# A change to a kernel

A Trainium2 kernel in Tile for eight cores. Each change is traced through the code before it is run; then its result is given, and at the end why.

## The inputs

From the reference program:

~~~python
D_MODEL = 1024
BATCH = 1
SEQ = 1024
DEPTH = 1
CHUNK = 64
A_HEADS = 8
A_DK = 128
A_DV = 128
A_CONV = 4
A_W = A_HEADS * A_DV
B_HEADS = 16
B_DH = 64
B_W = B_HEADS * B_DH
B_PREV_CHUNKS = 8
B_MAX_REL = 256
B_REL_SIZE = CHUNK - 1 + B_MAX_REL + 1
D_FF = 2816
FFN_CONV = 3
N_BRANCHES = 2
IN_SPLITS = (3 * A_W, 4 * A_W, 4 * A_W + A_HEADS, 4 * A_W + 2 * A_HEADS,
             4 * A_W + 2 * A_HEADS + B_W, 4 * A_W + 2 * A_HEADS + 2 * B_W,
             4 * A_W + 2 * A_HEADS + 3 * B_W)
IN_COLS = 4 * A_W + 2 * A_HEADS + 3 * B_W + N_BRANCHES * D_MODEL
DEEPNORM_ALPHA = (2.0 * DEPTH) ** 0.25
DEEPNORM_BETA = (8.0 * DEPTH) ** -0.25
LN_EPS = 1e-5
RMS_EPS = 1e-6
L2_EPS = 1e-6
NEG_INF = -1e30
kernel_name = "hybrid_deltanet_bandattn_convffn_deepnorm_adaln"
~~~

The reference program's inputs, by name, type and shape, before any split over the cores:

~~~text
x: bfloat16 [1, 1024, 1024]
c: bfloat16 [1, 1024]
w_ada: bfloat16 [1, 1024, 6144]
b_ada: bfloat16 [1, 6144]
w_in: bfloat16 [1, 1024, 9232]
b_gate: bfloat16 [1, 2048]
conv_a: bfloat16 [1, 4, 3072]
a_log: bfloat16 [1, 8]
dt_bias: bfloat16 [1, 8]
norm_a: bfloat16 [1, 128]
rel_bias: bfloat16 [1, 16, 320]
w_branch_a: bfloat16 [1, 1024, 1024]
w_branch_b: bfloat16 [1, 1024, 1024]
w_o: bfloat16 [1, 1024, 1024]
ln1_g: bfloat16 [1, 1024]
ln1_b: bfloat16 [1, 1024]
w_up: bfloat16 [1, 1024, 5632]
conv_ffn: bfloat16 [1, 3, 5632]
b_conv_ffn: bfloat16 [1, 5632]
w_down: bfloat16 [1, 2816, 1024]
ln2_g: bfloat16 [1, 1024]
ln2_b: bfloat16 [1, 1024]
~~~

## The kernel

This version passes the check below. Parts that the changes do not touch are left out, as marked.

~~~python
import math
import numpy as np
import ml_dtypes
from contextlib import ExitStack
from concourse import mybir, bass
from concourse.libnrt import PhysicalAddress
from concourse.replica_groups import get_dma_mask_from_physical, logical_to_physical_core_id
BF = mybir.dt.bfloat16
F32 = mybir.dt.float32
AF = mybir.ActivationFunctionType
OP = mybir.AluOpType
RG = [list(range(8))]
ALL = ("core_a", "core_b", "hbm")
ALPHA2 = math.sqrt(2.0)
FT = (128, 128, 96)
def input_shard_spec():
    return {
        "rel_bias": (None, ALL, None),
        "a_log": (None, ALL),
        "dt_bias": (None, ALL),
    }
def _consts():
    p = np.arange(128)[:, None]
    f = np.arange(128)[None, :]
    xor = p ^ f
    cols = [(p == f).astype(np.float32)]
    for l in range(7):
        s = 1 << l
        cols.append(((xor >= s) & (xor < 2 * s) & (f > p)).astype(np.float32))
    cols.append(np.where(p < f, 0.0, -1e30).astype(np.float32))
    cols.append(np.where(p <= f, 0.0, -1e30).astype(np.float32))
# ... lines 32 to 44 stand in the diff
    es = ExitStack()
    with es:
        per = es.enter_context(tc.sbuf_pool(name="per", bufs=1))
        ms = ExitStack()
        mid = ms.enter_context(tc.sbuf_pool(name="mid", bufs=1))
        dram = es.enter_context(tc.tile_pool(name="dram", bufs=1, space=bass.MemoryType.DRAM))
        ps = es.enter_context(tc.psum_pool(name="ps", bufs=1))
        def pmm(name="mm", dt=F32):
            return ps.tile([128, 512 if dt == F32 else 1024], dt, name=name, tag="mm", bufs=3)
        def pdd(name="d", dt=F32):
            return ps.tile([128, 512 if dt == F32 else 1024], dt, name=name, tag="d", bufs=3)
        def pbig(name="s"):
            return ps.tile([128, 1024], F32, name=name, tag="s", bufs=1)
        vr1 = per.tile([16, 128], BF, name="vr1")
        SP.dma_start(out=vr1[0:8, :], in_=ins["c"][0].rearrange("(k p) -> k p", p=128))
        SP.dma_start(out=vr1[8:14, :], in_=ins["b_ada"][0].rearrange("(m n) -> m n", m=6)[:, bass.ds(pid * 128, 128)])
# ... lines 61 to 66 stand in the diff
            SP.dma_start(out=adaw[:, :, m, :], in_=wa_v[:, :, bass.ds(pid * 128 + m * 1024, 128)])
        xs = [per.tile([128, 4, 1024], BF, name="xs%d" % h, tag="slA%d" % h) for h in range(2)]
        x_v = ins["x"][0].rearrange("(b p) d -> p b d", p=128)
        for b in range(2):
            SP.dma_start(out=xs[0][:, 2 * b:2 * b + 2, :], in_=x_v[:, 2 * b:2 * b + 2, :])
        zero = per.tile([128, 128], BF, name="zero")
        V.memset(zero[:], 0.0)
        wps = ps.tile([128, 512], F32, name="wps", tag="s", bufs=1)
        def warm(n):
            for _ in range(n):
                mm(wps[:], zero[:], zero[:].unsqueeze(1).to_broadcast([128, 4, 128]), start=True, stop=True)
        warm(8)
        p_ = pdd("vt1p", BF)
        PE.transpose(p_[:, 0:14], vr1[0:14, :], idt[0:14, 0:14])
# ... lines 81 to 88 left out
        def ada(ms, name, gates=()):
            n = len(ms)
            pa = pdd("pa" + name)
            for i, m in enumerate(ms):
                for k in range(8):
                    mm(pa[:, i:i + 1], adaw[:, k, m, :], cT[:, k:k + 1], start=(k == 0), stop=(k == 7))
            my = per.tile([128, n], F32, name="my" + name)
            V.tensor_tensor(my[:], pa[:, 0:n], vc1[:, 8 + ms[0]:8 + ms[0] + n], OP.add)
            for i, m in enumerate(ms):
                if m in (1, 4):
                    V.tensor_scalar(my[:, i:i + 1], my[:, i:i + 1], 1.0, None, OP.add)
            for g_ in gates:
                V.tensor_copy(g_, my[0:1, 0:1])
            al_ = per.tile([128, 8, n], F32, name="all" + name)
            with tc.collective(replica_groups=RG, shared_outs=[al_[:]], sems=1) as cc:
                inc = cc.remote_dma_broadcast_einops(al_[:], my[:], remote_sem=cc.sems[0], repeat="R p f -> S p R f")
                cc.wait_inc(cc.sems[0], inc, acquire=[al_[:]])
            return al_
        wi_all = [per.tile([128, 4, 8, 128], BF, name="wi_all%d" % i, tag="slD%d" % i) for i in range(2)]
        mod1 = ada((0, 1), "a", [wi_all[0][0:1, 0, 0, 0:1]])
        wi_v = ins["w_in"][0].rearrange("(k p) n -> p k n", p=128)
        wi = {}
        def load_wi(nm, off):
# ... lines 112 to 144 stand in the diff
        SP.dma_start(out=wvb[:], in_=wi_v[:, :, bass.ds(pid * 128 + 6160, 128)])
        for nm, off in (("z", 3072), ("ga", 7184), ("gb", 8208)):
# ... lines 147 to 152 stand in the diff
        for nm in ("w_branch_a", "w_branch_b"):
            wbr[nm] = per.tile([128, 8, 1024], BF, name=nm, tag=nm)
            v_ = ins[nm][0].rearrange("(k p) n -> p k n", p=128)
            for h in range(2):
                SP.dma_start(out=wbr[nm][:, 4 * h:4 * h + 4, :], in_=v_[:, 4 * h:4 * h + 4, :])
        hT = per.tile([128, 8, 1024], BF, name="hT", tag="slB")
        warm(6)
        def make_hT(hf):
            for k2 in range(4):
                pt = pmm("xt", BF) if k2 % 2 == 0 else pdd("xt", BF)
                for kk in range(2):
                    for b in range(4):
                        PE.transpose(pt[:, kk * 512 + b * 128:kk * 512 + (b + 1) * 128], xs[hf][:, b, (2 * k2 + kk) * 128:(2 * k2 + kk + 1) * 128], ident)
                for kk in range(2):
                    k = 2 * k2 + kk
                    dst, src = hT[:, k, hf * 512:(hf + 1) * 512], pt[:, kk * 512:(kk + 1) * 512]
                    if k2 % 2 == 0:
                        V.tensor_scalar(dst, src, mod1[:, k, 1:2], mod1[:, k, 0:1], OP.mult, OP.add)
                    else:
                        A.activation(dst, src, AF.Identity, scale=mod1[:, k, 1:2], bias=mod1[:, k, 0:1])
        def projh(nm, h):
            p_ = pmm("pj" + nm)
            for k in range(8):
                mm(p_[:], wi[nm][:, k, :], hT[:, k, h * 512:(h + 1) * 512], start=(k == 0), stop=(k == 7))
            return p_
        def proj(nm):
            for h in range(2):
                yield h, projh(nm, h)
        pre = mid.tile([128, 1027], BF, name="pre", tag="pre", bufs=2)
        V.memset(pre[:, 0:3], 0.0)
        for h in range(2):
# ... lines 184 to 197 stand in the diff
            for h in range(2):
                p_ = pmm("cv" + nm)
                for j in range(4):
                    mm(p_[:], dgA[:, j * 3 + s, :], pre[:, j + h * 512:j + h * 512 + 512], start=(j == 0), stop=(j == 3))
                th = mid.tile([128, 512], F32, name="th", tag="thz", bufs=2)
                A.activation(th[:], p_[:], AF.Tanh, scale=0.5)
                V.scalar_tensor_tensor(y[:, h * 512:(h + 1) * 512], th[:], 1.0, p_[:], OP.add, OP.mult)
            raw[nm] = y
        def convproj(nm, s):
            pre = mid.tile([128, 1027], BF, name="pre", tag="pre", bufs=2)
            V.memset(pre[:, 0:3], 0.0)
            for h, p_ in proj(nm):
                A.copy(pre[:, 3 + h * 512:3 + (h + 1) * 512], p_[:])
            conv(nm, s, pre)
# ... lines 212 to 239 left out
        A.activation(s_(11), s_(10), AF.Tanh, scale=0.5)
# ... lines 241 to 246 left out
        pg = pdd("pg")
        mm(pg[:, 0:8], cf[:, 0, :], s_(13), start=True, stop=True)
        mm(pg[:, 8:16], cf[:, 1, :], s_(13), start=True, stop=True)
        V.tensor_copy(sm[:, 17:19, :], pg[:, 0:16].rearrange("p (a b) -> p a b", a=2))
        V.scalar_tensor_tensor(s_(20), s_(4), -0.5, s_(17), OP.mult, OP.subtract)
        V.scalar_tensor_tensor(s_(16), s_(4), -0.5, s_(17), OP.mult, OP.add)
        V.tensor_tensor(s_(16), s_(16), s_(5), OP.add)
        V.tensor_tensor(s_(19), s_(18), s_(20), OP.add)
        Lh = mid.tile([128, 3, 2, 8], BF, name="Lh")
        L2 = sm[:, 16:18, :]
        R2 = sm[:, 29:31, :]
        V.tensor_copy(Lh[:, 0], L2)
        V.tensor_tensor(R2, L2, Lh[:, 0], OP.subtract)
# ... lines 260 to 265 stand in the diff
        KQ = mid.tile([128, 8, 256], BF, name="KQ")
# ... lines 267 to 275 stand in the diff
            for c in range(4):
                rowb(pd, a, gg * 4 + c, c, c == 3)
            E = mid.tile([128, 4, 128], F32, name="E", tag="E", bufs=2)
            for c in range(4):
                n = gg * 4 + c
                A.activation(E[:, c, :], pd[:, c * 128:(c + 1) * 128], AF.Exp, bias=sm[:, 20, n:n + 1])
            return E
        idb4 = ident.unsqueeze(1).to_broadcast([128, 4, 128])
        NL = [per.tile([128, 7, 4, 128], BF, name="NL%d" % gg, tag="slA%d" % gg) for gg in range(2)]
        TT, T = [], []
        for gg in range(2):
            pG = pdd("pG")
            for c in range(4):
                n = gg * 4 + c
                kc = raw["k"][:, n * 128:(n + 1) * 128]
                mm(pG[:, c * 128:(c + 1) * 128], kc, kc, start=True, stop=True)
            E = decay(0, 8, gg)
            NAT = mid.tile([128, 4, 128], BF, name="NAT", tag="NAT", bufs=2)
            V.scalar_tensor_tensor(NAT[:].rearrange("p a b -> p (a b)"), pG[:], -1.0,
                                   E[:].rearrange("p a b -> p (a b)"), OP.mult, OP.mult)
            for l in range(7):
# ... lines 297 to 338 stand in the diff
        for h, p_ in proj("qb"):
            for hd in range(2):
                sl = slice(64 * hd, 64 * hd + 64)
                A.mul(qz[sl, hd, h * 512:(h + 1) * 512], p_[sl, :], 0.125)
        kB = mid.tile([128, 1024], BF, name="kB")
        for h, p_ in proj("kb"):
            A.copy(kB[:, h * 512:(h + 1) * 512], p_[:])
        vB = mid.tile([128, 8, 128], BF, name="vB")
        for b in range(8):
            p_ = pmm("pv")
            for k in range(8):
                mm(p_[:, 0:128], hT[:, k, b * 128:(b + 1) * 128], wvb[:, k, :], start=(k == 0), stop=(k == 7))
            A.copy(vB[:, b, :], p_[:, 0:128])
        zs = mid.tile([128, 1024], BF, name="zs")
        for h, p_ in proj("z"):
# ... lines 354 to 359 stand in the diff
                rowb(pd, 1, gg * 4 + c, c, True, True)
            eq = mid.tile([128, 512], F32, name="eq", tag="E", bufs=2)
            A.activation(eq[:], pd[:], AF.Exp)
            V.tensor_tensor(qeg[:, gg * 4:gg * 4 + 4, :].rearrange("p a b -> p (a b)"), raw["q"][:, gg * 512:(gg + 1) * 512], eq[:], OP.mult)
            E = decay(1, 9, gg)
            pG = pdd("pG")
            for c in range(4):
                n = gg * 4 + c
                mm(pG[:, c * 128:(c + 1) * 128], raw["k"][:, n * 128:(n + 1) * 128], raw["q"][:, n * 128:(n + 1) * 128], start=True, stop=True)
            V.tensor_tensor(KQ[:, gg * 4:gg * 4 + 4, 128:256], pG[:].rearrange("p (a b) -> p a b", a=4), E[:], OP.mult)
        sumsq("q", s_(31), 1.28e-4, 1.28e-4 * 4e-6)
        pk = pdd("pk", BF)
        for n in range(8):
            PE.transpose(pk[:, n * 128:(n + 1) * 128], raw["k"][:, n * 128:(n + 1) * 128], ident)
        pk3 = pk[:].rearrange("p (a b) -> p a b", a=8)
        V.tensor_tensor(VK[:, :, 128:256], pk3, bc(s_(24)), OP.mult)
        V.tensor_tensor(KQ[:, :, 0:128], pk3, bc(s_(27)), OP.mult)
        pv = pdd("pvt", BF)
# ... lines 378 to 421 stand in the diff
        for n2 in range(4):
            p_ = pdd("puw")
            for c in range(2):
                n = n2 * 2 + c
                mm(p_[:, c * 256:(c + 1) * 256], TT[n // 4][:, n % 4, :], VK[:, n, :], start=True, stop=True)
            A.copy(UW[:, n2 * 2:n2 * 2 + 2, :].rearrange("p a b -> p (a b)"), p_[:])
            p_ = pdd("pmq")
            for c in range(2):
                n = n2 * 2 + c
                mm(p_[:, c * 256:(c + 1) * 256], UW[:, n, 128:256], KQ[:, n, :], start=True, stop=True)
            p3 = p_[:].rearrange("p (a b) -> p a b", a=2)
            A.mul(NMT[:, n2 * 2:n2 * 2 + 2, :], p3[:, :, 0:128], -1.0)
            V.tensor_tensor(Q2[:, n2 * 2:n2 * 2 + 2, :], qeg[:, n2 * 2:n2 * 2 + 2, :], p3[:, :, 128:256], OP.subtract)
        Sb = mid.tile([128, 8, 128], BF, name="Sb", tag="rawq")
        Sf = mid.tile([128, 128], F32, name="Sf", tag="Sf", bufs=2)
# ... lines 437 to 440 left out
        for gg in range(2):
            po = pdd("po")
            for c in range(4):
                n = gg * 4 + c
                if n < 7:
# ... lines 446 to 448 left out
                    V.scalar_tensor_tensor(Sb[:, n + 1, :], Sf[:], sm[:, 26, n:n + 1], p_[:, 0:128], OP.mult, OP.add)
                    Sf2 = mid.tile([128, 128], F32, name="Sf", tag="Sf", bufs=2)
                    V.scalar_tensor_tensor(Sf2[:], Sf[:], sm[:, 26, n:n + 1], p_[:, 0:128], OP.mult, OP.add)
                    Sf = Sf2
                mm(po[:, c * 128:(c + 1) * 128], UW[:, n, 0:128], KQ[:, n, 128:256], start=True, stop=False)
                mm(po[:, c * 128:(c + 1) * 128], Sb[:, n, :], Q2[:, n, :], start=False, stop=True)
            A.activation(sqo[:, gg * 512:(gg + 1) * 512], po[:], AF.Square)
            V.tensor_tensor(osb[:, gg * 512:(gg + 1) * 512], po[:], zs[:, gg * 512:(gg + 1) * 512], OP.mult)
        pso = pdd("pso")
        for n in range(8):
            mm(pso[:, n:n + 1], sqo[:, n * 128:(n + 1) * 128], onesb[:, 0:1], start=True, stop=True)
        V.scalar_tensor_tensor(s_(31), pso[:, 0:8], 1.0 / 128, s_(31), OP.mult, OP.add)
        G.tensor_tensor(s_(31), s_(31), NH[:], OP.pow)
        rh = mid.tile([128, 2, 8], BF, name="rh")
        V.tensor_copy(rh[:, 0], s_(31))
# ... lines 464 to 470 stand in the diff
            for c in range(4):
                n = gg * 4 + c
                for i in range(2):
                    mm(p_[:, c * 128:(c + 1) * 128], rh[:, i, n:n + 1].to_broadcast([128, 128]), ident, start=(i == 0), stop=(i == 1))
            V.scalar_tensor_tensor(oaT[:, gg * 4:gg * 4 + 4, :].rearrange("p a b -> p (a b)"), osb[:, gg * 512:(gg + 1) * 512], nw2[:, 0:1], p_[:], OP.mult, OP.mult)
        def a2a(src, name):
            dst = per.tile(list(src.shape), BF, name=name)
            with tc.collective(replica_groups=RG, shared_outs=[dst[:]], sems=1) as cc:
                inc = cc.remote_dma_broadcast_einops(dst[:], src[:], remote_sem=cc.sems[0], rearrange="R p S f -> S p R f")
# ... lines 480 to 488 stand in the diff
            A.activation(th[:], p_[:], AF.Tanh, scale=0.5, bias=hb[:, gi:gi + 1])
            G.tensor_scalar(gsb[:, h * 4:h * 4 + 4, gi, :], th[:].rearrange("p (a b) -> p a b", a=4), 0.5, 0.5, OP.mult, OP.add)
        oB = mid.tile([128, 8, 128], BF, name="oB")
        mx = mid.tile([128, 16, 4], F32, name="mx")
        def unit(b, hd):
            nb = min(b, 4) + 1
            W = nb * 128
            k0 = (b - nb + 1) * 128
            j0 = 640 - W
            i_ = b * 2 + hd
            p_ = pbig("sc")
            for c0 in range(0, W, 512):
# ... lines 501 to 510 stand in the diff
                PE.transpose(pt[:, c * 128:(c + 1) * 128], Pm[:, c * 128:(c + 1) * 128], ident)
            PT = mid.tile([128, 640], BF, name="PT", tag="PT", bufs=2)
            V.tensor_copy(PT[:, 0:W], pt[:, 0:W])
            po_ = pmm("pPV")
            for c in range(nb):
                mm(po_[:, 0:64], PT[:, c * 128:(c + 1) * 128], vB[:, b - nb + 1 + c, 64 * hd:64 * hd + 64], start=(c == 0), stop=(c == nb - 1))
            A.mul(oB[:, b, 64 * hd:64 * hd + 64], po_[:, 0:64], mx[:, i_, 3:4])
        for b in range(8):
            for hd in range(2):
                unit(b, hd)
            if 1 <= b < 5:
                gate_half((b - 1) // 2, (b - 1) % 2)
            if b == 4:
                gR = per.tile([128, 8, 256], BF, name="gR")
                gsv = gsb[:].rearrange("p s g t -> p s (g t)")
                with tc.collective(replica_groups=RG, shared_outs=[gR[:]], sems=1) as cc:
                    inc = cc.remote_dma_broadcast_einops(gR[:], gsv, remote_sem=cc.sems[0], rearrange="R p S f -> S p R f")
                    cc.wait_inc(cc.sems[0], inc, acquire=[gR[:]])
        obT = mid.tile([128, 8, 128], BF, name="obT", tag="kB")
        pt = pmm("pob", BF)
        for b in range(8):
            PE.transpose(pt[:, b * 128:(b + 1) * 128], oB[:, b, :], ident)
        V.tensor_copy(obT[:].rearrange("p a b -> p (a b)"), pt[:])
        obR = a2a(obT, "obR")
        wd = [per.tile([128, 8, 1024], BF, name="wd0", tag="slB"), None, None]
        for h in range(2):
# ... lines 537 to 546 stand in the diff
        ms.close()
        p3 = es.enter_context(tc.sbuf_pool(name="p3", bufs=1, reuse_waits="tile"))
        lnr = p3.tile([128, 4, 1024], BF, name="lnr")
        wup = p3.tile([128, 8, 2, 352], BF, name="wup")
        wu_v = ins["w_up"][0].rearrange("(k p) n -> p k n", p=128)
        for g in range(2):
            SP.dma_start(out=wup[:, :, g, :], in_=wu_v[:, :, bass.ds(pid * 352 + g * 2816, 352)])
        for i, nm in enumerate(("ln1_g", "ln1_b", "ln2_g", "ln2_b")):
            SP.dma_start(out=lnr[:, i, :], in_=ins[nm][0:1, :].to_broadcast([128, 1024]))
        def fold(t):
            for r in range(8):
                w_ = wd[t][:, r, :] if t != 1 else wd[1][r // 4][:, r % 4, :]
                V.tensor_tensor(w_[0:FT[t]], w_[0:FT[t]], grow[0:FT[t], 1, :], OP.mult)
        mT = p3.tile([128, 8, 128], BF, name="mT")
        for jj in range(2):
            pp = []
            for nm, src in (("w_branch_a", oaR), ("w_branch_b", obR)):
                p_ = pdd("pbr") if nm == "w_branch_a" else pmm("pbr")
                for c in range(4):
                    j = jj * 4 + c
                    for r in range(8):
                        mm(p_[:, c * 128:(c + 1) * 128], wbr[nm][:, r, j * 128:(j + 1) * 128], src[:, r, :], start=(r == 0), stop=(r == 7))
                pp.append(p_)
            ta = p3.tile([128, 2, 4, 128], F32, name="ta", tag="ta", bufs=1)
            for gi in range(2):
                V.tensor_tensor(ta[:, gi], pp[gi][:].rearrange("p (a b) -> p a b", a=4), gR[:, jj * 4:jj * 4 + 4, gi * 128:(gi + 1) * 128], OP.mult)
            V.tensor_tensor(mT[:, jj * 4:jj * 4 + 4, :], ta[:, 0], ta[:, 1], OP.add)
# ... lines 574 to 596 left out
        for kk in range(2):
            pt = pmm("pxn", BF) if kk else pdd("pxn", BF)
# ... lines 599 to 601 left out
            for c in range(4):
                k = kk * 4 + c
                src = pt[:, c * 128:(c + 1) * 128].rearrange("p (a b) -> p a b", a=2)
# ... lines 605 to 609 left out
        with tc.collective(replica_groups=RG, shared_outs=[h_[:] for h_ in h2R], sems=2) as cc:
            incs = [cc.remote_dma_broadcast_einops(h2R[hf][:], h2[:, hf].rearrange("p k t -> p (k t)"), remote_sem=cc.sems[hf], repeat="R p f -> S p R f")
                    for hf in range(2)]
            for hf in range(2):
                cc.wait_inc(cc.sems[hf], incs[hf], acquire=[h2R[hf][:]])
# ... lines 615 to 622 left out
        up = []
# ... lines 624 to 627 left out
        def up_tile(hf, t):
            M = FT[t]
            for g in range(2):
                p_ = pmm("pup") if g else pdd("pup")
                for k in range(8):
                    mm(p_[0:M, :], wup[:, k, g, t * 128:t * 128 + M], h2R[hf][:, :, k * 64:(k + 1) * 64], start=(k == 0), stop=(k == 7))
                dst = up[g * 3 + t][0:M, 2:1026].rearrange("m (r h t) -> m r h t", r=8, h=2)[:, :, hf, :]
                src = p_[0:M, :].rearrange("m (r t) -> m r t", r=8)
                if g == 0:
                    A.copy(dst, src)
                else:
                    V.tensor_copy(dst, src)
        for t in range(3):
            up_tile(0, t)
        aR = []
        for t in range(3):
            up_tile(1, t)
            M = FT[t]
            at = p3.tile([128, 8, 128], BF, name="at%d" % t)
# ... lines 647 to 667 stand in the diff
            mm(py[h][:], ident, x1[:, sl], start=True, stop=False)
        for t in range(3):
            M = FT[t]
            for h in range(2):
                sl = slice(h * 512, (h + 1) * 512)
                for r in range(8):
                    w_ = wd[t][:, r, :] if t != 1 else wd[1][r // 4][:, r % 4, :]
                    mm(py[h][:], aR[t][0:M, r, :], w_[0:M, sl], start=False, stop=(t == 2 and r == 7))
        mv = lnstats(py, "2")
        yo = p3.tile([128, 1024], BF, name="yo")
        yf = p3.tile([128, 1024], F32, name="yf", tag="ta")
        for h in range(2):
            sl = slice(h * 512, (h + 1) * 512)
            V.scalar_tensor_tensor(yf[:, sl], py[h][:], mv[:, 0:1], lnr[:, 2, sl], OP.subtract, OP.mult)
# ... lines 682 to 697 stand in the diff
~~~

## The check

Each version is built for the chip and then run in the instruction-level simulator with its race detector on. The run must end, and the outputs must be finite and agree with the reference within bounds. A version can fail by a data race, a semaphore race, a deadlock, NaN or inf, wrong values, a read of memory that it has not written, or a refusal by the build. The simulator fills memory that was never written with NaN and refuses most reads of bytes that still belong to an earlier tile. Tile gives a tile its slot at its first write; tiles of one tag take their slots in the order in which the code first writes them, while other ready work may be reordered; a deadlock over slots is found when the kernel is built.

## Change 1, to the kernel above

~~~diff
--- before.py
+++ after.py
@@ -32,13 +32,15 @@
     cols.append((p + f == 127).astype(np.float32))
     cb = np.concatenate(cols, axis=1).astype(ml_dtypes.bfloat16)
     cf = np.concatenate([(p <= f).astype(np.float32), np.ones((128, 128), np.float32)], axis=1).astype(np.float32)
-    return cb, cf
+    cs = (np.arange(48)[:, None] % 16 == np.arange(16)[None, :]).astype(ml_dtypes.bfloat16)
+    return cb, cf, cs
 def kernel(tc, ins, outs):
     nc = tc.nc
     out = outs[0]
     PE, V, A, G, SP = nc.tensor, nc.vector, nc.scalar, nc.gpsimd, nc.sync
     mm = PE.matmul
-    cb_np, cf_np = _consts()
+    cb_np, cf_np, cs_np = _consts()
+    cs_d = nc.inline_tensor(cs_np, name="const_s")
     cb_d = nc.inline_tensor(cb_np, name="const_b")
     cf_d = nc.inline_tensor(cf_np, name="const_f")
     pid = nc.sync.partition_id()
@@ -61,6 +63,11 @@
         idt = per.tile([128, 128], BF, name="idt")
         SP.dma_start(out=idt[:], in_=cb_d[:, 0:128])
         ident = idt[:]
+        al = per.tile([128, 2], BF, name="al")
+        SP.dma_start(out=al[:, 0:1], in_=ins["a_log"][0].rearrange("(a b) -> a b", b=1).to_broadcast([128, 1]))
+        SP.dma_start(out=al[:, 1:2], in_=ins["dt_bias"][0].rearrange("(a b) -> a b", b=1).to_broadcast([128, 1]))
+        rel = per.tile([2, 320], BF, name="rel")
+        SP.dma_start(out=rel[:], in_=ins["rel_bias"][0])
         adaw = per.tile([128, 8, 6, 128], BF, name="adaw", tag="slC")
         wa_v = ins["w_ada"][0].rearrange("(k p) n -> p k n", p=128)
         for m in (0, 1):
@@ -112,33 +119,29 @@
             wi[nm] = wi_all[len(wi) // 4][:, len(wi) % 4]
             SP.dma_start(out=wi[nm], in_=wi_v[:, :, bass.ds(pid * 128 + off, 128)])
         load_wi("k", 1024)
-        vr = per.tile([128, 128], BF, name="vr")
+        vca = per.tile([12, 128], BF, name="vca")
+        vr = per.tile([32, 128], BF, name="vr")
         V.memset(vr[:], 0.0)
-        SP.dma_start(out=vr[30:42, :], in_=ins["conv_a"][0].rearrange("j (s n) -> j s n", s=3)[:, :, bass.ds(pid * 128, 128)])
+        SP.dma_start(out=vca[:], in_=ins["conv_a"][0].rearrange("j (s n) -> j s n", s=3)[:, :, bass.ds(pid * 128, 128)])
         for b in range(2):
             SP.dma_start(out=xs[1][:, 2 * b:2 * b + 2, :], in_=x_v[:, 4 + 2 * b:6 + 2 * b, :])
         wba = per.tile([128, 8, 2], BF, name="wba")
         for j in range(2):
             SP.dma_start(out=wba[:, :, j:j + 1], in_=wi_v[:, :, bass.ds(pid + 4096 + 8 * j, 1)])
-        al = per.tile([128, 2], BF, name="al")
-        SP.dma_start(out=al[:, 0:1], in_=ins["a_log"][0].rearrange("(a b) -> a b", b=1).to_broadcast([128, 1]))
-        SP.dma_start(out=al[:, 1:2], in_=ins["dt_bias"][0].rearrange("(a b) -> a b", b=1).to_broadcast([128, 1]))
-        rel = per.tile([2, 320], BF, name="rel")
-        SP.dma_start(out=rel[:], in_=ins["rel_bias"][0])
-        SP.dma_start(out=vr[14:22, :], in_=ins["ln1_g"][0].rearrange("(k p) -> k p", p=128))
-        SP.dma_start(out=vr[22:30, :], in_=ins["ln1_b"][0].rearrange("(k p) -> k p", p=128))
-        SP.dma_start(out=vr[42:43, :], in_=ins["norm_a"][:, :])
-        SP.dma_start(out=vr[43:45, :], in_=ins["b_gate"][0].rearrange("(m n) -> m n", m=2)[:, bass.ds(pid * 128, 128)])
-        for t in range(3):
-            SP.dma_start(out=vr[45 + 6 * t:51 + 6 * t, 0:FT[t]],
-                         in_=ins["conv_ffn"][0].rearrange("j (g n) -> j g n", g=2)[:, :, bass.ds(pid * 352 + 128 * t, FT[t])])
-            SP.dma_start(out=vr[63 + 2 * t:65 + 2 * t, 0:FT[t]],
-                         in_=ins["b_conv_ffn"][0].rearrange("(g n) -> g n", g=2)[:, bass.ds(pid * 352 + 128 * t, FT[t])])
         load_wi("q", 0)
         cb = per.tile([128, 11, 128], BF, name="cb")
         SP.dma_start(out=cb[:], in_=cb_d[:, :].rearrange("p (a b) -> p a b", a=11))
         cf = per.tile([128, 2, 128], F32, name="cf")
         SP.dma_start(out=cf[:], in_=cf_d[:, :].rearrange("p (a b) -> p a b", a=2))
+        SP.dma_start(out=vr[0:8, :], in_=ins["ln1_g"][0].rearrange("(k p) -> k p", p=128))
+        SP.dma_start(out=vr[8:16, :], in_=ins["ln1_b"][0].rearrange("(k p) -> k p", p=128))
+        SP.dma_start(out=vr[16:17, :], in_=ins["norm_a"][:, :])
+        SP.dma_start(out=vr[17:19, :], in_=ins["b_gate"][0].rearrange("(m n) -> m n", m=2)[:, bass.ds(pid * 128, 128)])
+        vrf = per.tile([8, 352], BF, name="vrf")
+        SP.dma_start(out=vrf[0:6, :], in_=ins["conv_ffn"][0].rearrange("j (g n) -> j g n", g=2)[:, :, bass.ds(pid * 352, 352)])
+        SP.dma_start(out=vrf[6:8, :], in_=ins["b_conv_ffn"][0].rearrange("(g n) -> g n", g=2)[:, bass.ds(pid * 352, 352)])
+        cs = per.tile([48, 16], BF, name="cs")
+        SP.dma_start(out=cs[:], in_=cs_d[:, :])
         for nm, off in (("v", 2048), ("qb", 4112), ("kb", 5136)):
             load_wi(nm, off)
         wvb = per.tile([128, 8, 128], BF, name="wvb")
@@ -147,6 +150,20 @@
             load_wi(nm, off)
         for m in (2, 3, 4, 5):
             SP.dma_start(out=adaw[:, :, m, :], in_=wa_v[:, :, bass.ds(pid * 128 + m * 1024, 128)])
+        ext = mid.tile([2, 768], BF, name="ext", tag="E", bufs=2)
+        V.tensor_copy(ext[:, 0:384], rel[:, 319:320].to_broadcast([2, 384]))
+        V.tensor_copy(ext[:, 383:703], rel[:, ::-1])
+        V.tensor_copy(ext[:, 702:768], rel[:, 0:1].to_broadcast([2, 66]))
+        extd = dram.tile([2, 768], BF, name="extd")
+        SP.dma_start(out=extd[:], in_=ext[:])
+        bias = mid.tile([128, 2, 640], BF, name="bias")
+        ebase = extd[:]
+        bfls = []
+        for h in range(2):
+            src = bass.AP(ebase.tensor, ebase.offset + h * 768, [[1, 128], [1, 640]])
+            bfl = mid.tile([128, 640], BF, name="bfl", tag="Pm", bufs=2)
+            bfls.append(bfl)
+            SP.dma_start(out=bfl[:], in_=src)
         xo = per.tile([128, 1024], BF, name="xo")
         SP.dma_start(out=xo[:], in_=ins["x"][0][bass.ds(pid * 128, 128), :])
         wbr = {}
@@ -184,14 +201,14 @@
             make_hT(h)
             A.copy(pre[:, 3 + h * 512:3 + (h + 1) * 512], projh("k", h)[:])
         pt = pdd("vtp", BF)
-        PE.transpose(pt[:, 0:128], vr[:], ident)
-        vc = per.tile([128, 72], F32, name="vc")
-        V.tensor_copy(vc[:], pt[:, 0:72])
+        PE.transpose(pt[:, 0:12], vca[:], idt[0:12, 0:12])
+        vcc = per.tile([128, 12], F32, name="vcc")
+        V.tensor_copy(vcc[:], pt[:, 0:12])
         dgA = per.tile([128, 12, 128], BF, name="dgA", tag="dg")
         for s_ in (1, 0, 2):
             for j in range(4):
                 i = j * 3 + s_
-                V.tensor_scalar(dgA[:, i, :], ident, vc[:, 30 + i:31 + i], None, OP.mult)
+                V.tensor_scalar(dgA[:, i, :], ident, vcc[:, i:i + 1], None, OP.mult)
         raw = {}
         def conv(nm, s, pre):
             y = mid.tile([128, 1024], BF, name="raw" + nm)
@@ -260,6 +277,10 @@
         V.tensor_copy(Lh[:, 1], R2)
         V.tensor_tensor(R2, R2, Lh[:, 1], OP.subtract)
         V.tensor_copy(Lh[:, 2], R2)
+        plt = pdd("plt", BF)
+        PE.transpose(plt[0:48, 0:128], Lh[:].rearrange("p a b c -> p (a b c)"), ident)
+        LT = mid.tile([48, 128], BF, name="LT")
+        V.tensor_copy(LT[:], plt[0:48, 0:128])
         A.activation(sm[:, 24:28, :], sm[:, 16:20, :], AF.Exp)
         V.tensor_scalar(s_(28), s_(8), 0.5, None, OP.mult)
         VK = mid.tile([128, 8, 256], BF, name="VK")
@@ -267,9 +288,8 @@
         qeg = mid.tile([128, 8, 128], BF, name="qeg")
         bc = lambda ap: ap.unsqueeze(2).to_broadcast([128, 8, 128])
         def rowb(p_, a, n, c, last, first=False):
-            for i in range(3):
-                mm(p_[:, c * 128:(c + 1) * 128], Lh[:, i, a, n:n + 1].to_broadcast([128, 128]), ident,
-                   start=first and i == 0, stop=last and i == 2, skip_group_check=True)
+            mm(p_[:, c * 128:(c + 1) * 128], cs[:, a * 8 + n:a * 8 + n + 1].to_broadcast([48, 128]), LT[:],
+               start=first, stop=last, skip_group_check=True)
         def decay(a, mask, gg):
             pd = pdd("pdA")
             mm(pd[:], ident, cb[:, mask, :].unsqueeze(1).to_broadcast([128, 4, 128]), start=True, stop=False, skip_group_check=True)
@@ -297,42 +317,67 @@
                 eng = V if l < 2 else G
                 eng.tensor_tensor(NL[gg][:, l], NAT[:], cb[:, 1 + l, :].unsqueeze(1).to_broadcast([128, 4, 128]), OP.mult)
                 if l == 0:
-                    tt = mid.tile([128, 4, 128], BF, name="TT", tag="TT", bufs=4)
+                    tt = mid.tile([128, 4, 128], BF, name="TT%d" % gg)
                     V.tensor_tensor(tt[:], NL[gg][:, 0], idb4, OP.add)
                     TT.append(tt)
         f4 = lambda t_: t_[:].rearrange("p a b -> p (a b)")
+        def half(ap, l, o):
+            return ap.rearrange("p (a t s) -> p a t s", t=2, s=1 << l)[:, :, o, :]
+        def half4(ap, l, o):
+            return ap.rearrange("p c (a t s) -> p (c a) t s", t=2, s=1 << l)[:, :, o, :]
+        def ps4(p_, l):
+            return p_[:, 0:256].rearrange("p (c s) -> p c s", s=1 << l)
         for gg in range(2):
             p_ = pdd("pT0", BF)
             for c in range(4):
                 PE.transpose(p_[:, c * 128:(c + 1) * 128], TT[gg][:, c, :], ident)
-            t_ = mid.tile([128, 4, 128], BF, name="T", tag="T", bufs=4)
+            t_ = mid.tile([128, 4, 128], BF, name="T%d" % gg)
             V.tensor_copy(f4(t_), p_[:, 0:512])
             T.append(t_)
+        idf = mid.tile([128, 4, 128], BF, name="idf")
+        V.tensor_copy(idf[:], idb4)
         for l in range(1, 7):
             for gg in range(2):
+                X = mid.tile([128, 4, 128], BF, name="X", tag="X", bufs=4)
+                V.tensor_copy(half4(X[:], l, 1), half4(idf[:], l, 1))
                 px = pdd("pX")
                 for c in range(4):
-                    mm(px[:, c * 128:(c + 1) * 128], NL[gg][:, l, c, :], T[gg][:, c, :], start=True, stop=True)
-                X = mid.tile([128, 4, 128], BF, name="X", tag="X", bufs=2)
-                V.tensor_tensor(X[:], px[:].rearrange("p (a b) -> p a b", a=4), idb4, OP.add)
+                    mm(px[:, c * 64:(c + 1) * 64], NL[gg][:, l, c, :], half(T[gg][:, c, :], l, 0), start=True, stop=True)
+                V.tensor_tensor(half4(X[:], l, 0), ps4(px, l), half4(idf[:], l, 0), OP.add)
                 if l < 6:
                     p_ = pdd("pT")
                     for c in range(4):
-                        mm(p_[:, c * 128:(c + 1) * 128], TT[gg][:, c, :], X[:, c, :], start=True, stop=True)
-                    t_ = mid.tile([128, 4, 128], BF, name="T", tag="T", bufs=4)
-                    A.copy(f4(t_), p_[:])
-                    T[gg] = t_
+                        mm(p_[:, c * 64:(c + 1) * 64], TT[gg][:, c, :], half(X[:, c, :], l, 0), start=True, stop=True)
+                    A.copy(half4(T[gg][:], l, 0), ps4(p_, l))
                 p_ = pdd("pTT")
                 for c in range(4):
-                    mm(p_[:, c * 128:(c + 1) * 128], X[:, c, :], TT[gg][:, c, :], start=True, stop=True)
-                tt = mid.tile([128, 4, 128], BF, name="TT", tag="TT", bufs=4)
+                    mm(p_[:, c * 64:(c + 1) * 64], X[:, c, :], half(TT[gg][:, c, :], l, 1), start=True, stop=True)
                 if gg == 0:
-                    V.tensor_copy(f4(tt), p_[:])
+                    V.tensor_copy(half4(TT[gg][:], l, 1), ps4(p_, l))
                 else:
-                    A.copy(f4(tt), p_[:])
-                TT[gg] = tt
+                    A.copy(half4(TT[gg][:], l, 1), ps4(p_, l))
+        pt = pdd("vtp", BF)
+        PE.transpose(pt[:, 0:32], vr[:], idt[0:32, 0:32])
+        for t in range(3):
+            PE.transpose(pt[0:FT[t], 32 + 8 * t:40 + 8 * t], vrf[:, t * 128:t * 128 + FT[t]], idt[0:8, 0:8])
+        vc = per.tile([128, 56], F32, name="vc")
+        V.tensor_copy(vc[:, 0:48], pt[:, 0:48])
+        V.tensor_copy(vc[0:96, 48:56], pt[0:96, 48:56])
         convproj("q", 0)
-        convproj("v", 2)
+        prev = mid.tile([128, 1027], BF, name="prev")
+        V.memset(prev[:, 0:3], 0.0)
+        for h, p_ in proj("v"):
+            A.copy(prev[:, 3 + h * 512:3 + (h + 1) * 512], p_[:])
+        raw["v"] = mid.tile([128, 1024], BF, name="rawv")
+        for h in range(2):
+            acc = mid.tile([128, 512], F32, name="acc", tag="acc", bufs=2)
+            tap = lambda j: prev[:, j + h * 512:j + h * 512 + 512]
+            G.tensor_scalar(acc[:], tap(3), vcc[:, 11:12], None, OP.mult)
+            for j in range(3):
+                G.scalar_tensor_tensor(acc[:], tap(j), vcc[:, j * 3 + 2:j * 3 + 3], acc[:], OP.mult, OP.add)
+            th = mid.tile([128, 512], F32, name="th", tag="thz", bufs=2)
+            A.activation(th[:], acc[:], AF.Tanh, scale=0.5)
+            V.scalar_tensor_tensor(raw["v"][:, h * 512:(h + 1) * 512], th[:], 1.0, acc[:], OP.add, OP.mult)
         qz = mid.tile([128, 2, 1024], BF, name="qz")
         G.memset(qz[64:128, 0, :], 0.0)
         G.memset(qz[0:64, 1, :], 0.0)
@@ -354,6 +399,19 @@
             th = mid.tile([128, 512], F32, name="thz", tag="thz", bufs=2)
             A.activation(th[:], p_[:], AF.Tanh, scale=0.5)
             V.scalar_tensor_tensor(zs[:, h * 512:(h + 1) * 512], th[:], 1.0, p_[:], OP.add, OP.mult)
+        for h in range(2):
+            p_ = pbig("pfl")
+            mm(p_[:, 0:512], cb[:, 10, :], bfls[h][:, 0:512], start=True, stop=True)
+            mm(p_[:, 512:640], cb[:, 10, :], bfls[h][:, 512:640], start=True, stop=True)
+            A.copy(bias[:, h, :], p_[:, 0:640])
+        V.memset(bias[0:64, :, 576:640], -1e30)
+        V.memset(bias[64:128, :, 0:64], -1e30)
+        mod2 = ada((2, 3, 4, 5), "b")
+        wd_v = ins["w_down"][0].rearrange("(R f) n -> f R n", f=352)
+        wbr["w_o"] = per.tile([128, 8, 1024], BF, name="w_o", tag="slC")
+        v_ = ins["w_o"][0].rearrange("(k p) n -> p k n", p=128)
+        for h in range(2):
+            SP.dma_start(out=wbr["w_o"][:, 4 * h:4 * h + 4, :], in_=v_[:, 4 * h:4 * h + 4, :])
         for gg in range(2):
             pd = pdd("pdQ")
             for c in range(4):
@@ -378,44 +436,6 @@
         for n in range(8):
             PE.transpose(pv[:, n * 128:(n + 1) * 128], raw["v"][:, n * 128:(n + 1) * 128], ident)
         V.tensor_tensor(VK[:, :, 0:128], pv[:].rearrange("p (a b) -> p a b", a=8), bc(s_(28)), OP.mult)
-        ext = mid.tile([2, 768], BF, name="ext", tag="E", bufs=2)
-        V.tensor_copy(ext[:, 0:384], rel[:, 319:320].to_broadcast([2, 384]))
-        V.tensor_copy(ext[:, 383:703], rel[:, ::-1])
-        V.tensor_copy(ext[:, 702:768], rel[:, 0:1].to_broadcast([2, 66]))
-        extd = dram.tile([2, 768], BF, name="extd")
-        G.dma_start(out=extd[:], in_=ext[:])
-        bias = mid.tile([128, 2, 640], BF, name="bias")
-        ebase = extd[:]
-        for h in range(2):
-            src = bass.AP(ebase.tensor, ebase.offset + h * 768, [[1, 128], [1, 640]])
-            bfl = mid.tile([128, 640], BF, name="bfl", tag="Pm", bufs=2)
-            G.dma_start(out=bfl[:], in_=src)
-            p_ = pbig("pfl")
-            mm(p_[:, 0:512], cb[:, 10, :], bfl[:, 0:512], start=True, stop=True)
-            mm(p_[:, 512:640], cb[:, 10, :], bfl[:, 512:640], start=True, stop=True)
-            A.copy(bias[:, h, :], p_[:, 0:640])
-        V.memset(bias[0:64, :, 576:640], -1e30)
-        V.memset(bias[64:128, :, 0:64], -1e30)
-        mod2 = ada((2, 3, 4, 5), "b")
-        wd_v = ins["w_down"][0].rearrange("(R f) n -> f R n", f=352)
-        wbr["w_o"] = per.tile([128, 8, 1024], BF, name="w_o", tag="slC")
-        v_ = ins["w_o"][0].rearrange("(k p) n -> p k n", p=128)
-        for h in range(2):
-            SP.dma_start(out=wbr["w_o"][:, 4 * h:4 * h + 4, :], in_=v_[:, 4 * h:4 * h + 4, :])
-        m2b = per.tile([128, 8, 2], BF, name="m2b")
-        V.tensor_scalar(m2b[:, :, 0], mod2[:, :, 0], 1.0 / math.sqrt(ALPHA2), None, OP.mult)
-        V.tensor_scalar(m2b[:, :, 1], mod2[:, :, 3], 1.0 / math.sqrt(ALPHA2), None, OP.mult)
-        grow = per.tile([128, 2, 1024], BF, name="grow")
-        for i in range(2):
-            for h in range(2):
-                p_ = pdd("pgr")
-                for c in range(4):
-                    mm(p_[:, c * 128:(c + 1) * 128], m2b[:, h * 4 + c, i:i + 1].to_broadcast([128, 128]), ident, start=True, stop=True)
-                A.copy(grow[:, i, h * 512:(h + 1) * 512], p_[:])
-        GB2 = per.tile([128, 2, 8], F32, name="GB2")
-        V.tensor_tensor(GB2[:, 0, :], vc[:, 14:22], mod2[:, :, 2], OP.mult)
-        V.tensor_tensor(GB2[:, 1, :], vc[:, 22:30], mod2[:, :, 2], OP.mult)
-        V.tensor_tensor(GB2[:, 1, :], GB2[:, 1, :], mod2[:, :, 1], OP.add)
         UW = mid.tile([128, 8, 256], BF, name="UW")
         NMT = mid.tile([128, 8, 128], BF, name="NMT", tag="NMT")
         Q2 = qeg
@@ -464,7 +484,7 @@
         V.tensor_tensor(s_(32), s_(31), rh[:, 0], OP.subtract)
         V.tensor_copy(rh[:, 1], s_(32))
         nw2 = per.tile([128, 1], F32, name="nw2")
-        V.tensor_scalar(nw2[:], vc[:, 42:43], 0.5, None, OP.mult)
+        V.tensor_scalar(nw2[:], vc[:, 16:17], 0.5, None, OP.mult)
         oaT = mid.tile([128, 8, 128], BF, name="oaT", tag="rawk")
         for gg in range(2):
             p_ = pdd("prr")
@@ -480,9 +500,23 @@
                 cc.wait_inc(cc.sems[0], inc, acquire=[dst[:]])
             return dst
         oaR = a2a(oaT, "oaR")
+        m2b = per.tile([128, 8, 2], BF, name="m2b")
+        V.tensor_scalar(m2b[:, :, 0], mod2[:, :, 0], 1.0 / math.sqrt(ALPHA2), None, OP.mult)
+        V.tensor_scalar(m2b[:, :, 1], mod2[:, :, 3], 1.0 / math.sqrt(ALPHA2), None, OP.mult)
+        grow = per.tile([128, 2, 1024], BF, name="grow")
+        for i in range(2):
+            for h in range(2):
+                p_ = pdd("pgr")
+                for c in range(4):
+                    mm(p_[:, c * 128:(c + 1) * 128], m2b[:, h * 4 + c, i:i + 1].to_broadcast([128, 128]), ident, start=True, stop=True)
+                A.copy(grow[:, i, h * 512:(h + 1) * 512], p_[:])
+        GB2 = per.tile([128, 2, 8], F32, name="GB2")
+        V.tensor_tensor(GB2[:, 0, :], vc[:, 0:8], mod2[:, :, 2], OP.mult)
+        V.tensor_tensor(GB2[:, 1, :], vc[:, 8:16], mod2[:, :, 2], OP.mult)
+        V.tensor_tensor(GB2[:, 1, :], GB2[:, 1, :], mod2[:, :, 1], OP.add)
         gsb = mid.tile([128, 8, 2, 128], BF, name="gsb")
         hb = per.tile([128, 2], F32, name="hb")
-        V.tensor_scalar(hb[:], vc[:, 43:45], 0.5, None, OP.mult)
+        V.tensor_scalar(hb[:], vc[:, 17:19], 0.5, None, OP.mult)
         def gate_half(gi, h):
             p_ = projh(("ga", "gb")[gi], h)
             th = mid.tile([128, 512], F32, name="thz", tag="thz", bufs=2)
@@ -501,10 +535,9 @@
                 cw = min(512, W - c0)
                 mm(p_[:, c0:c0 + cw], qz[:, hd, b * 128:(b + 1) * 128], kB[:, k0 + c0:k0 + c0 + cw], start=True, stop=True)
             S = mid.tile([128, 640], F32, name="S", tag="S", bufs=2)
-            V.tensor_tensor_reduce(S[:, 0:W], p_[:, 0:W], bias[:, hd, j0:640], 1.0, -3e38, OP.add, OP.max, mx[:, i_, 0:1])
-            V.tensor_scalar(mx[:, i_, 1:2], mx[:, i_, 0:1], -1.0, None, OP.mult)
+            V.tensor_tensor_reduce(S[:, 0:W], p_[:, 0:W], bias[:, hd, j0:640], -1.0, 3e38, OP.add, OP.min, mx[:, i_, 1:2])
             Pm = mid.tile([128, 640], BF, name="Pm", tag="Pm", bufs=2)
-            A.activation(Pm[:, 0:W], S[:, 0:W], AF.Exp, bias=mx[:, i_, 1:2], accum_out=mx[:, i_, 2:3])
+            A.activation(Pm[:, 0:W], S[:, 0:W], AF.Exp, bias=mx[:, i_, 1:2], scale=-1.0, accum_out=mx[:, i_, 2:3])
             V.reciprocal(mx[:, i_, 3:4], mx[:, i_, 2:3])
             pt = pmm("pP", BF)
             for c in range(nb):
@@ -537,10 +570,9 @@
             SP.dma_start(out=wd[0][:, 4 * h:4 * h + 4, :], in_=wd_v[0:128, 4 * h:4 * h + 4, :])
         for k in range(8):
             V.tensor_tensor(wbr["w_o"][:, k, :], wbr["w_o"][:, k, :], grow[:, 0, :], OP.mult)
-        dgF = per.tile([128, 18, 128], BF, name="dgF", tag="dg")
-        for t in range(3):
-            for i in range(6):
-                G.tensor_scalar(dgF[:, t * 6 + i, :], ident, vc[:, 45 + 6 * t + i:46 + 6 * t + i], None, OP.mult)
+        dgF = per.tile([128, 6, 96], BF, name="dgF", tag="dg")
+        for i in range(6):
+            G.tensor_scalar(dgF[0:96, i, :], idt[0:96, 0:96], vc[0:96, 48 + i:49 + i], None, OP.mult)
         wd[1] = [per.tile([128, 4, 1024], BF, name="wd1%d" % h, tag="slA%d" % h) for h in range(2)]
         for h in range(2):
             SP.dma_start(out=wd[1][h][:], in_=wd_v[128:256, 4 * h:4 * h + 4, :])
@@ -647,21 +679,34 @@
             if M < 128:
                 G.memset(at[M:128], 0.0)
             for h in range(2):
-                pp = []
-                for g in range(2):
-                    p_ = pmm("pcv") if g else pdd("pcv")
-                    for j in range(3):
-                        mm(p_[0:M, :], dgF[0:M, t * 6 + j * 2 + g, 0:M], up[g * 3 + t][0:M, j + h * 512:j + h * 512 + 512], start=(j == 0), stop=(j == 2))
-                    pp.append(p_)
+                hs = slice(h * 512, (h + 1) * 512)
                 sg = p3.tile([128, 512], BF, name="sg", tag="sg", bufs=2)
-                bcol = 63 + 2 * t
-                A.activation(sg[0:M, :], pp[0][0:M, :], AF.Silu, bias=vc[0:M, bcol:bcol + 1])
-                V.scalar_tensor_tensor(at[0:M, h * 4:h * 4 + 4, :].rearrange("p a b -> p (a b)"), pp[1][0:M, :], vc[0:M, bcol + 1:bcol + 2], sg[0:M, :], OP.add, OP.mult)
+                a_o = at[0:M, h * 4:h * 4 + 4, :].rearrange("p a b -> p (a b)")
+                col = lambda i: vc[0:M, 32 + 8 * t + i:33 + 8 * t + i]
+                if t == 2:
+                    pp = []
+                    for g in range(2):
+                        p_ = pmm("pcv") if g else pdd("pcv")
+                        for j in range(3):
+                            mm(p_[0:M, :], dgF[0:M, j * 2 + g, 0:M], up[g * 3 + t][0:M, j + h * 512:j + h * 512 + 512], start=(j == 0), stop=(j == 2))
+                        pp.append(p_)
+                    A.activation(sg[0:M, :], pp[0][0:M, :], AF.Silu, bias=col(6))
+                    V.scalar_tensor_tensor(a_o, pp[1][0:M, :], col(7), sg[0:M, :], OP.add, OP.mult)
+                else:
+                    acs = []
+                    for g in range(2):
+                        tap = lambda j: up[g * 3 + t][:, j + h * 512:j + h * 512 + 512]
+                        ac = p3.tile([128, 512], F32, name="ac", tag="ac", bufs=4)
+                        A.activation(ac[:], tap(2), AF.Identity, scale=col(4 + g), bias=col(6 + g))
+                        eng = V if g else G
+                        eng.scalar_tensor_tensor(ac[:], tap(1), col(2 + g), ac[:], OP.mult, OP.add)
+                        eng.scalar_tensor_tensor(ac[:], tap(0), col(g), ac[:], OP.mult, OP.add)
+                        acs.append(ac)
+                    A.activation(sg[:], acs[0][:], AF.Silu)
+                    V.tensor_tensor(a_o, acs[1][:], sg[:], OP.mult)
             aR.append(a2a(at, "aR%d" % t))
             if t < 2:
                 fold(t + 1)
-        yR = per.tile([128, 8, 1024], BF, name="yR", tag="w_branch_a")
-        G.memset(yR[:], 0.0)
         py = [pdd("py0"), pmm("py1")]
         for h in range(2):
             sl = slice(h * 512, (h + 1) * 512)
@@ -682,16 +727,18 @@
         for h in range(2):
             sl = slice(h * 512, (h + 1) * 512)
             V.scalar_tensor_tensor(yo[:, sl], yf[:, sl], mv[:, 2:3], lnr[:, 3, sl], OP.mult, OP.add)
-        with tc.collective(replica_groups=RG, shared_outs=[yR[:]], sems=1) as cc:
+        yR = [wbr["w_branch_a"][:, 0:4, :], wbr["w_branch_b"][:, 0:4, :]]
+        with tc.collective(replica_groups=RG, shared_outs=yR, sems=2) as cc:
             for arm in tc.SwitchCoreId([mybir.EngineType.Pool], n=128):
-                base = arm.logical - arm.logical % 8
+                me = arm.logical % 8
+                base = arm.logical - me
                 dst = PhysicalAddress.from_phys(logical_to_physical_core_id(base, arm.node_id_4), node_id=arm.node_id_4)
-                cc.remote_dma(yR[:, arm.logical % 8, :], yo[:], remote_sem=cc.sems[0], pid=dst.pnc, routing_id=dst.rid,
+                cc.remote_dma(yR[me // 4][:, me % 4, :], yo[:], remote_sem=cc.sems[me // 4], pid=dst.pnc, routing_id=dst.rid,
                               dma_engine_mask=get_dma_mask_from_physical(arm.pa.phys, dst.phys))
-                if arm.logical % 8 == 0:
-                    total = 0
-                    for r in range(8):
-                        src = logical_to_physical_core_id(base + r, arm.node_id_4)
-                        total += get_dma_mask_from_physical(src, dst.phys).bit_count()
-                    cc.wait_inc(cc.sems[0], total, acquire=[yR[:]])
-        SP.dma_start(out=out[0].rearrange("(r p) d -> p r d", p=128), in_=yR[:])
+                if me == 0:
+                    for g in range(2):
+                        total = sum(get_dma_mask_from_physical(logical_to_physical_core_id(base + r, arm.node_id_4), dst.phys).bit_count()
+                                    for r in range(4 * g, 4 * g + 4))
+                        cc.wait_inc(cc.sems[g], total, acquire=[yR[g]])
+        for g in range(2):
+            SP.dma_start(out=out[0].rearrange("(r p) d -> p r d", p=128)[:, 4 * g:4 * g + 4, :], in_=yR[g])
~~~

### Trace

1. The hunks, in order.
- `_consts` also returns `cs`, [48,16]; it becomes an inline tensor.
- `al` and `rel` loads move up.
- `vr` shrinks to 32 rows; `vca` [12,128], `vrf` [8,352] and `cs` [48,16] are new.
- `ext`/`extd`/`bfl` move ahead and go from G to SP (tags `E`, `Pm`); `bfls` keeps both tiles.
- `vcc` [128,12] feeds `dgA`.
- `LT` is a transpose of `Lh`; `rowb` becomes one K=48 matmul.
- The inverse loop works in place on `TT0/1`, `T0/1`, half the columns; `X` gets four slots; `idf` is new.
- `vc` [128,56] is built later; the v convolution goes to G with `prev`, `acc`.
- `pfl`, `mod2` and the `w_o` load move up; `m2b`, `grow`, `GB2` move down.
- New `vc` indices for `nw2`, `hb`; softmax sign flip; `dgF` [128,6,96]; FFN taps on A/G/V for t<2 (tag `ac`).
- `yR` becomes halves of the branch weights, with two semaphores.

2. Loads and columns. `vca` row is j*3+s, so `vcc[:, i:i + 1]` with i=j*3+s matches. `vr` is zeroed, then rows 0–7, 8–15, 16, 17–18 are loaded; readers use 0:8, 8:16, 16:17, 17:19. `vrf` row is j*2+g, biases 6 and 7. The transposes put t=0 at columns 32–39, t=1 at 40–47, t=2 at 48–55 on 96 partitions. `vc[:, 0:48]` is fully written; 48:56 is written and read only on 0:96, since `dgF` and `col` use 0:96 or M=96. All bf16 transposes write even, aligned runs. No NaN fill is reached here.

3. `vc` moved after the inverse: does any printed reader come sooner? `dgA` now reads `vcc`; `GB2`, `nw2`, `hb`, `dgF` and `col` all stand later. Closed for the printed lines.

4. `ext` chain. `rel` is loaded early on SP. V writes 0:384, 383:703, 702:768, which covers 768. SP stores `extd`, then reads h*768+p+f, at most 127+639=766 within a row. The Trainium skill's DMA page says two DMAs on one queue are not ordered, so the store-to-load order must come from a semaphore; Tile derives it from the `extd` accesses, whose tensor is named in `bass.AP(ebase.tensor, ...)`. Could SP waiting for V stall V? The three copies need only `rel`, and V work written before them needs loads already issued. No cycle. The two `bfl` take both `Pm` slots and are freed by the `pfl` matmuls, long before `unit` writes `Pm`. `ext` is first in tag `E` and is freed by its store.

5. `rowb`. `Lh` flattened gives row i*16+a*8+n. `cs` column a*8+n is 1 on rows p with p%16 equal to it, so the product sums i=0,1,2 of `LT`, each exact in fp32. K is 48 in both operands. In `decay` the mask matmul starts the bank and four rowb calls have `start=False`; the last, c=3, stops. In `pdQ` each call has `start=True` on its own 128 columns with nothing to accumulate later, so clearing the bank's bits does no harm. Row start is 0 throughout, so no second row tile writes the bank.

6. Inverse, l=1, s=2. `half(T, 1, 0)` is [128,32,2], 64 columns, into `px[:, c*64:(c+1)*64]`; four chunks give 256. `half4` merges c (stride 128) and a (32 steps of 4), 128 blocks of 2; `ps4` gives 128 blocks of 2 in order c*32+a. l=3: 32 blocks of 8 on both. l=6: a=1, four blocks of 64. Is the algebra preserved? NL[l]^T has rows in odd blocks and columns in even blocks, so px is zero in odd columns; X there equals identity, which the copy from `idf` provides. T·X changes only even columns of T. X^T·TT changes only odd columns of TT, as an even column of TT has no odd-block rows. Both in-place updates match the old result.

7. In-place hazards. `pT` reads old TT before the `pTT` copy writes TT; `px` read T before `A.copy(half4(T...))`. Tile tracks these write-after-read pairs. The `pTT` matmul reads all of X, whose odd half is written by the first copy and even half by the add. Four X slots are taken in code order, each freed by its `pTT` matmul; nothing later is needed to free one.

8. The v convolution. Taps 3,0,1,2 use `vcc` 11,2,5,8 = j*3+2. `prev` 0:3 is zeroed, 3:1027 copied; the last index is 3+512+511=1026. `acc` is fp32 and all G operands are SBUF, so the rule that GpSimd cannot touch PSUM is kept. Partitions match one to one, so no Q7 core reads another's share. Is `scalar_tensor_tensor` with a pointer scalar available on G? The Trainium skill does not say; the elementwise form needs no cross-partition access. A residual build risk.

9. `pfl` and `mod2`. `pbig` and `wps` share tag `s`; the last printed `warm` precedes both the old and new place. `adaw` m=2..5 is loaded before `ada`, and `w_o` takes slot `slC` after those matmuls. Every core issues the collectives in the same code order. `grow` and `GB2` are written before the `w_o` multiplication and the fold. No printed read stands between.

10. Softmax. With scale -1 applied to the sum, S=-(score+bias) and the min is -max, stored in column 1. Exp of -S plus column 1 gives score-max; masked entries are S=+1e30 and give 0. Column 0 has no printed reader. The position of the scale is not documented in the Trainium skill; 1.0 hid it before. If it scaled only one input, values would be wrong; that is a small residual doubt.

11. FFN taps. Tap 2 uses col 4+g with bias 6+g, tap 1 uses 2+g, tap 0 uses g, equal to j*2+g. The lambdas are called within their iteration. `ac` needs two per h and has four. For t=2, `dgF[0:M, j*2+g, 0:M]` is 96 by 96, written on 0:96.

12. Output. Old `yR` was memset so that non-zero cores had written bytes to store. Now both halves hold loaded weights, so the store reads written memory on every core. Cores 0–3 send to `sems[0]`, 4–7 to `sems[1]`; core 0 waits each total over r=0..3 and 4..7. Slots me%4 are disjoint. Could a peer overwrite core 0's weights before its `pbr` matmuls finish? A peer's `yo` needs `aR` data from core 0, which descends from `at`, `up`, `h2R`, `mT` and those matmuls. Ordered by data.

13. Space. `mid`: TT+T 8192→4096, X 2048→4096, plus idf 1024, prev 2054, acc 4096, LT 256: about +5.4 KB. `per` falls by about 0.5 KB, mainly from `dg` 4608→3072. `p3` adds 8 KB for `ac` in space that `mid` vacated. Tiles such as `sqo` and `osb` stand in omitted lines, so the total cannot be formed; the growth leaves a build risk.

14. Weighing. No certain fault appears. The riskiest new access is the remote write into branch weights, closed by the data chain from `pbr` to `aR`. Remaining doubts are SBUF space, the G opcode and the scale's meaning. The forecast is a pass.

Verdict before the run: it passes the check (chance of passing: 70 in 100).

### Result

The version was refused by the build.

~~~text
ValueError: I-873: Engine Pool is invalid for TensorScalarPtr instruction. Must be DVE. A scalar_tensor_tensor runs only on the Vector engine (DVE), and the compiler refuses the program. Use nc.vector.scalar_tensor_tensor
~~~

## Trying a fix

Step 8 found it: I-873 names Pool and TensorScalarPtr, which is `G.scalar_tensor_tensor` in the v taps. The same slip stands in the FFN taps where `eng` is `G` for g=0. Both belong on V; `G.tensor_scalar` can stay on G, as `dgF` uses it there.

~~~diff
--- before.py
+++ after.py
@@ -375,5 +375,5 @@
             G.tensor_scalar(acc[:], tap(3), vcc[:, 11:12], None, OP.mult)
             for j in range(3):
-                G.scalar_tensor_tensor(acc[:], tap(j), vcc[:, j * 3 + 2:j * 3 + 3], acc[:], OP.mult, OP.add)
+                V.scalar_tensor_tensor(acc[:], tap(j), vcc[:, j * 3 + 2:j * 3 + 3], acc[:], OP.mult, OP.add)
             th = mid.tile([128, 512], F32, name="th", tag="thz", bufs=2)
             A.activation(th[:], acc[:], AF.Tanh, scale=0.5)
@@ -699,7 +699,6 @@
                         ac = p3.tile([128, 512], F32, name="ac", tag="ac", bufs=4)
                         A.activation(ac[:], tap(2), AF.Identity, scale=col(4 + g), bias=col(6 + g))
-                        eng = V if g else G
-                        eng.scalar_tensor_tensor(ac[:], tap(1), col(2 + g), ac[:], OP.mult, OP.add)
-                        eng.scalar_tensor_tensor(ac[:], tap(0), col(g), ac[:], OP.mult, OP.add)
+                        V.scalar_tensor_tensor(ac[:], tap(1), col(2 + g), ac[:], OP.mult, OP.add)
+                        V.scalar_tensor_tensor(ac[:], tap(0), col(g), ac[:], OP.mult, OP.add)
                         acs.append(ac)
                     A.activation(sg[:], acs[0][:], AF.Silu)
~~~

No `scalar_tensor_tensor` is left on Pool in the printed lines, and the arithmetic and tiles are unchanged. V now waits for G's first tap into `acc`, but G needs nothing later from V, so no cycle arises. The refusal came early, so it may have hidden a fault: SBUF space with `idf`, `prev` and `acc`, the scale of `tensor_tensor_reduce`, or the remote write into the branch weights. These leave moderate doubt. Chance of passing: 75 in 100.

The patched version was refused by the build.

~~~text
ValueError: Not enough space for pool "mid" with 82.5625 kb per partition, max_allocated=0 in MemoryType.SB. There was 79.09375 kb per partition left
Pool allocated at kernel.py:51
~~~

### A second try, on top of the first

The opcode refusal is gone; the build now reaches the SBUF fault that it hid. Pool "mid" asks for 82.5625 kb per partition and 79.09375 kb is left, so it is 3.46875 kb, or 3552 bytes, too large. The change adds `acc` with two slots of 2048 bytes, besides `prev`, `idf` and `LT`, which outweighs what the inverse loop saved. A repair must free at least 3552 bytes. Tag `E` already has two slots of 2048 bytes; at the v taps its `decay(0, 8, gg)` tiles are spent, and `eq` comes later. Putting `acc` there frees 4096 bytes and leaves `th` its own tag. Pool `p3` grew likewise by four slots of `ac`, though only two are held at once, so two suffice there.

~~~diff
--- before.py
+++ after.py
@@ -371,5 +371,5 @@
         raw["v"] = mid.tile([128, 1024], BF, name="rawv")
         for h in range(2):
-            acc = mid.tile([128, 512], F32, name="acc", tag="acc", bufs=2)
+            acc = mid.tile([128, 512], F32, name="acc", tag="E", bufs=2)
             tap = lambda j: prev[:, j + h * 512:j + h * 512 + 512]
             G.tensor_scalar(acc[:], tap(3), vcc[:, 11:12], None, OP.mult)
@@ -697,5 +697,5 @@
                     for g in range(2):
                         tap = lambda j: up[g * 3 + t][:, j + h * 512:j + h * 512 + 512]
-                        ac = p3.tile([128, 512], F32, name="ac", tag="ac", bufs=4)
+                        ac = p3.tile([128, 512], F32, name="ac", tag="ac", bufs=2)
                         A.activation(ac[:], tap(2), AF.Identity, scale=col(4 + g), bias=col(6 + g))
                         V.scalar_tensor_tensor(ac[:], tap(1), col(2 + g), ac[:], OP.mult, OP.add)
~~~

`mid` falls by 4096 bytes against the 3552 needed, so 544 remain. Each `acc` is freed by its last V read, before `eq` and the later `E` tiles; each `ac` pair is freed by `Silu` and the product, before the next `h`. Neither wait needs later work, so no slot deadlock arises. The total of `p3` rests on omitted lines, and the reduce's scale and the remote write into the branch weights are still untried. Chance of passing: 76 in 100.

The patched version passed the check.

The run confirms both cures for the check: neither refusal returns, and outputs agree. The patched version was not run on a chip. The patch gives up Pool's share of the taps except `tap(3)`, and overlap: `acc` now waits on the `E` slots, and later `E` tiles on `acc`. Cutting `ac` to two slots limits overlap too; no run shows that `p3` needed it. The remark on `p3` is a precaution, since part of that pool is left out.

## Why change 1 failed

The first refusal is a rule on opcodes, and the message states it: Pool does not take this form, whatever its operands. Before the change, the printed lines issued it only through `V`; the compute instructions that they gave G were `tensor_scalar`, `tensor_tensor` and `memset`. The change adds six such instructions in the v taps (three taps, two halves) and eight in the FFN taps (two per half, two halves, t=0 and t=1). Any one of the fourteen is enough.

The second rule is one of space: all tags of a pool, each with its slots, must fit in what the pools still open leave free. The change saves 4096 bytes on `TT` and `T`, but spends 2048 more on `X`, 4096 on `acc`, about 2 KB on `prev`, 1024 on `idf` and 256 on `LT`. That is a growth of about 5.4 KB, more than the shortfall, so the version before the change fitted. `acc` is needed only between the spent `decay` tiles and `eq`, so it can take their slots.

On a chip. The build refuses this version, so no program exists and nothing reaches a chip.

The trace in hindsight. Step 8 asked the right question, "Is `scalar_tensor_tensor` with a pointer scalar available on G?", and then left it as "A residual build risk", reasoning that "the elementwise form needs no cross-partition access". That shows the partitions are safe, not that the opcode exists on Pool. The printed code hinted at the answer, since each earlier printed use is on V.

Step 11 checked indices and slots of the FFN taps but never the engine in `eng = V if g else G`. Step 14 wrote "No certain fault appears", which was false, reduced the matter to a doubt about "the G opcode", forecast a pass, and named the remote write into the branch weights as the riskiest access; the patched version keeps that write and passes.

Step 13 had the growth right at "about +5.4 KB" and called it a build risk; the second run bore it out, once the opcode refusal no longer hid it. A total could not be formed, but a growth of that size with no slots shared was a reason for a lower forecast. Step 10's doubt about the scale is met by the patched version, which keeps that line and agrees with the reference.

To carry over. When a change moves elementwise work from the Vector engine to Pool, check each opcode, including those reached through an engine variable, against what Pool accepts: `scalar_tensor_tensor` is Vector only, as the message says. Then count the new tiles against the pool, and look for a spent tag whose slots are at least as large before adding a new one.
